# A change to a kernel

A Trainium2 kernel in raw Bass. Each change is traced through the code before it is run; then its result is given, and at the end why.

## The inputs

From the reference program:

~~~python
D_MODEL = 2048
BATCH = 1
SEQ = 512
DEPTH = 1
DEC_BATCH = 8
DEC_SEQ = 4
PAST_LEN = 4096
PAGE_SIZE = 128
HEAD_DIM = 128
N_META = 16
H_ATT = D_MODEL // 256
H_CONV = D_MODEL // 512
H_MLSTM = D_MODEL // 512
D_ATT = H_ATT * HEAD_DIM
D_CONV = H_CONV * HEAD_DIM
D_MLSTM = H_MLSTM * HEAD_DIM
D_MIX = D_ATT + D_CONV + D_MLSTM
CONV_WIDTH = 3
D_FF = 4 * D_MODEL
Q_BLOCK = 128
CHUNK = 128
D_IN = 3 * D_ATT + 3 * D_CONV + 4 * D_MLSTM + 2 * H_MLSTM
ALPHA = (2 * DEPTH) ** 0.25
BETA_INIT = (8 * DEPTH) ** -0.25
SB_SCALE = HEAD_DIM ** -0.5
SB_BIAS_INIT = -6.0
MLSTM_K_SCALE = HEAD_DIM ** -0.5
LN_EPS = 1e-5
RMS_EPS = 1e-6
kernel_name = 'hymba_sb_conv_mlstm_step'
_drawn_inputs = setup_inputs
def setup_inputs(seed: int = 0) -> dict:
    key = jax.random.key(seed)
    ks = jax.random.split(key, 23)
    f32 = jnp.float32
    n_pages = PAST_LEN // PAGE_SIZE
    n_phys = (DEC_BATCH * n_pages * 5) // 4
    def nrm(k, shape, scale=1.0):
        return jax.random.normal(k, shape, f32) * scale
    page_table = jax.random.permutation(ks[4], n_phys)[: DEC_BATCH * n_pages]
    page_table = page_table.reshape(DEC_BATCH, n_pages).astype(jnp.int32)
    return {
        'x_prompt': nrm(ks[0], (BATCH, SEQ, D_MODEL)),
        'x_sample': nrm(ks[1], (DEC_BATCH, DEC_SEQ, D_MODEL)),
        'cache_k': nrm(ks[2], (DEPTH, n_phys, PAGE_SIZE, H_ATT, HEAD_DIM)),
        'cache_v': nrm(ks[3], (DEPTH, n_phys, PAGE_SIZE, H_ATT, HEAD_DIM)),
        'page_table': page_table,
        'state_conv': nrm(ks[5], (DEPTH, DEC_BATCH, CONV_WIDTH - 1, D_CONV)),
        'state_C': nrm(ks[6], (DEPTH, DEC_BATCH, H_MLSTM, HEAD_DIM, HEAD_DIM), 0.1),
        'state_n': nrm(ks[7], (DEPTH, DEC_BATCH, H_MLSTM, HEAD_DIM), 0.1),
        'state_m': nrm(ks[8], (DEPTH, DEC_BATCH, H_MLSTM)),
        'meta_tokens': nrm(ks[9], (N_META, D_MODEL)),
        'w_in': nrm(ks[10], (DEPTH, D_MODEL, D_IN), D_MODEL ** -0.5),
        'sb_bias': SB_BIAS_INIT + nrm(ks[22], (DEPTH, H_ATT), 0.1),
        'conv_w': nrm(ks[11], (DEPTH, CONV_WIDTH, D_CONV), CONV_WIDTH ** -0.5),
        'b_i': nrm(ks[12], (DEPTH, H_MLSTM), 0.1),
        'b_f': 3.0 + nrm(ks[13], (DEPTH, H_MLSTM), 0.5),
        'g_mix': 1.0 + nrm(ks[14], (DEPTH, D_MIX), 0.05),
        'w_out': nrm(ks[15], (DEPTH, D_MIX, D_MODEL), BETA_INIT * D_MIX ** -0.5),
        'ln1_g': 1.0 + nrm(ks[16], (DEPTH, D_MODEL), 0.05),
        'ln1_b': nrm(ks[17], (DEPTH, D_MODEL), 0.02),
        'w_up': nrm(ks[18], (DEPTH, D_MODEL, D_FF), D_MODEL ** -0.5),
        'w_down': nrm(ks[19], (DEPTH, D_FF, D_MODEL), BETA_INIT * D_FF ** -0.5),
        'ln2_g': 1.0 + nrm(ks[20], (DEPTH, D_MODEL), 0.05),
        'ln2_b': nrm(ks[21], (DEPTH, D_MODEL), 0.02),
    }
def setup_inputs(seed=0):
    import zlib
    import numpy as np
    out = dict(_drawn_inputs(seed))
    spreads = {}
    factors = {'ln1_b': 2.687, 'ln2_b': 2.772}
    for name, (base, spread) in spreads.items():
        noise = np.random.default_rng([zlib.crc32(name.encode()), seed]).standard_normal(out[name].shape)
        drawn = base * np.exp(spread * noise) if base else spread * noise
        out[name] = __import__('jax').numpy.asarray(drawn.astype(out[name].dtype))
    for name, factor in factors.items():
        out[name] = (out[name] * factor).astype(out[name].dtype)
    return out
~~~

## The kernel

This version passes the check below. Parts that the changes do not touch are left out, as marked.

~~~python
import math
from contextlib import ExitStack
import concourse.bass as bass
from concourse import mybir
F32 = mybir.dt.float32
F32R = mybir.dt.float32r
I32 = mybir.dt.int32
ALU = mybir.AluOpType
ACT = mybir.ActivationFunctionType
P = 128
D = 2048
KT = D // P
# ... lines 13 to 15 left out
NB, NQ = 8, 4
NS = NB * NQ
T = TP + NS
HALF = T // 2
NTT = 5
TAIL = T - 4 * P
# ... lines 22 to 25 left out
HA, HC, HM = 8, 4, 4
HD = 128
NPAGE, PAGE = 32, 128
# ... lines 29 to 37 left out
COL_GATE = U_GATE * HD
class Chain:
    def __init__(self, eng, sem, base=0):
        self.eng, self.sem, self.base, self.n = eng, sem, base, 0
    def __call__(self, ins):
        self.n += 1
        ins.then_inc(self.sem, 1)
        self.eng.wait_ge(self.sem, self.base + self.n)
# ... lines 46 to 61 left out
NJ = HA // 2
# ... lines 63 to 65 left out
CK = 4
# ... lines 67 to 92 left out
def value_issue(m):
    n = value_before(m)
    return TAIL_SLOT - 2 if m in (LAST, LAST + 1) else (-1 if n is None else n // 2) + LAG
# ... lines 96 to 103 left out
def phase_project(nc, dram, keep):
    ident, qs, o_dec = (keep[x] for x in ("ident", "qs", "o_dec"))
# ... lines 106 to 109 left out
    with ExitStack() as ctx:
        def sb(name, shape, dt=F32):
            return ctx.enter_context(nc.sbuf_tensor("prj_" + name, shape, dt))
        def sem(name):
            keep["prj_sems"].append(nc.alloc_semaphore("prj_" + name))
            return keep["prj_sems"][-1]
# ... lines 116 to 146 left out
        G = ps("G", [P, 4, 512])
        S = ps("S", [P, 2, 512])
        O, X = ps("O", [P, 512]), ps("X", [P, 512])
        BANKS = [G[:, i, :] for i in range(4)] + [S[:, 0, :], S[:, 1, :], O[:, :], X[:, :]]
        x_in = [sem(f"x_in{i}") for i in range(NTT)]
        raw_full = [sem(f"raw_full{i}") for i in range(RAW)]
        stored = [sem(f"stored{i}") for i in range(STAGE)]
        k_in = [sem(f"k_in{i}") for i in range(2)]
        v_in = [sem(f"v_in{i}") for i in range(VR)]
        (x_ps, xh_done, xl_done, scratch_out, hi_done, lo_done, unit0_done, chunk_done, evac_done, consts, small_in, pages_in,
         table_in, kt_done, q_done, qk_done, p_done, dve, a_done, aT_ps, aT_done, av_done, o_copied, oT_ps,
         o_taken, gate_in, gate_dve, gate_act, gate_ps, gate_out, att_in) = (sem(x) for x in (
             "x_ps xh_done xl_done scratch_out hi_done lo_done unit0_done chunk_done evac_done consts small_in pages_in "
             "table_in kt_done q_done qk_done p_done dve a_done aT_ps aT_done av_done o_copied oT_ps "
             "o_taken gate_in gate_dve gate_act gate_ps gate_out att_in").split())
        v_in += [sem(f"v_last{i}") for i in range(EXTRA)]
# ... lines 163 to 172 left out
        def load_w(eng, n):
            if n >= RAW:
                eng.wait_ge(lo_done, n - RAW + 1)
            if gate_chunk(n):
                k0 = 8 * (n - QCHUNK)
                src = w_in[:, k0:k0 + 8, COL_GATE + 8 - P:COL_GATE + 8]
                out = flat(raw[n % RAW][:, :, :]).rearrange("p (k n) -> p k n", k=8)
            else:
                p, part = pair_and_part(n)
                src = w_in[:, CK * part:CK * part + CK, 2 * P * p:2 * P * (p + 1)]
                out = raw[n % RAW][:, :, :]
            eng.dma_start(out, src).then_inc(raw_full[n % RAW], 16)
        @block.sync
        def _(sp):
# ... lines 187 to 198 left out
            def load_v(m):
                if value_before(m) is not None:
# ... lines 201 to 205 left out
                for q in range(2):
                    src = dram["cache_v"][0][page_of(sp, dram, pages, b * NPAGE + 8 * (2 * half + q) + s)].rearrange("a t h d -> (a t) (h d)")
                    sp.dma_start(value(m, q), src).then_inc(v_in[value_slot(m)], 16)
# ... lines 209 to 218 left out
            def load_heads():
                sp.wait_ge(kt_done, NB * NSTEP)
                sp.dma_start(bias8, every_partition(dram["sb_bias"], HA)).then_inc(att_in, 16)
                for h in range(2):
                    for j, u in enumerate((U_Q, U_K, U_V)):
                        is_stored(sp, u + h)
                        sp.dma_start(keep["heads"][h][j], dram["prj_scratch"][u + h]).then_inc(att_in, 16)
# ... lines 226 to 257 left out
            sp.wait_ge(att_in, 112)
# ... lines 259 to 262 left out
        def _(po):
            G_ = nc.gpsimd
            G_.memset(ident[:, :], 0.0).then_inc(consts, 1)
            po.wait_ge(consts, 1)
            G_.affine_select(out=ident[:, :], in_=ident[:, :], compare_op=ALU.not_equal, fill=1.0, base=0,
# ... lines 268 to 322 left out
        def _(pe):
            mm, tr = nc.tensor.matmul, nc.tensor.transpose
            pe.wait_ge(consts, 2)
            for t, (t0, r) in enumerate(TT):
                pe.wait_ge(x_in[t], 32 if t in (0, 4) else 16)
                for g in range(4):
# ... lines 329 to 332 left out
                    for k in range(4):
                        last = tr(BANKS[n % 8][:, k * r:(k + 1) * r], x_nat[t][0:r, (4 * g + k) * P:(4 * g + k + 1) * P],
                                  ident[0:r, 0:r])
# ... lines 336 to 394 left out
            def turn(b, half):
# ... lines 396 to 400 left out
                for s in range(4):
                    last = tr(X[:, s * P:(s + 1) * P], prob[:, (4 * half + s) * P:(4 * half + s + 1) * P], ident[:, :])
                last.then_inc(aT_ps, 1)
            def turn_output(b):
                pe.wait_ge(o_copied, b + 1)
                pe.wait_ge(aT_done, min(2 * b + 4, 2 * NB))
                for g in range(2):
                    last = tr(X[:, g * HD:(g + 1) * HD], o_sb[:, g * HD:(g + 1) * HD], ident[:, :])
                last.then_inc(oT_ps, 1)
            def turn_gates():
# ... lines 411 to 413 left out
                for n, row in enumerate((gap, drop)):
                    for t, (t0, r) in enumerate(TT):
                        tr(S[0:r, 0, 64 * n + HM * t:64 * n + HM * (t + 1)], row[:, t0:t0 + r], ident[0:HM, 0:HM])
                tr(S[0:NB, 0, 32:32 + HM], small[:, 64:64 + NB], ident[0:HM, 0:HM]).then_inc(gate_ps, 1)
# ... lines 418 to 435 left out
        def _(ac):
# ... lines 437 to 444 left out
            for x in stage:
                A(x[:, 0:NMETA], ident[:, 0:NMETA], ACT.Copy, scale=0.0)
# ... lines 447 to 545 left out
        def _(dv):
# ... lines 547 to 584 left out
            def take_output(b):
                dv.wait_ge(oT_ps, b + 1)
                for g in range(2):
                    src = X[:, g * HD:(g + 1) * HD].rearrange("p (j c) -> p j c", j=NJ)[:, :, NQ * g:NQ * (g + 1)]
                    ins = V.tensor_copy(o_dec[:, g:HA:2, NQ * b:NQ * (b + 1)], src)
# ... lines 590 to 646 left out
def phase_mix(nc, dram, keep, rest):
    ident, ones, o_dec, g_mix, hT = keep["ident"], keep["ones"], keep["o_dec"], keep["g_mix"], keep["hT"]
    w_raw, wh0, wl0 = rest["raw"], rest["wh0"], rest["wl0"]
    prj = dram["prj_scratch"]
    with ExitStack() as ctx:
        def sb(name, shape, dt=F32):
            return ctx.enter_context(nc.sbuf_tensor("mix_" + name, shape, dt))
        def sem(name):
            return ctx.enter_context(nc.semaphore("mix_" + name))
# ... lines 656 to 658 left out
        heads = keep["heads"] + [att[h % 2] for h in range(2, HA)]
        cnv = [[sb(f"cnv{s}{j}", [P, T]) for j in range(3)] for s in range(2)]
        mls = [[sb(f"mls{s}{j}", [P, T]) for j in range(4)] for s in range(2)]
        kvn = [sb(f"kvn{i}", [P, 2, NTT, HD]) for i in range(2)]
# ... lines 663 to 698 left out
        kn = [kvn[i][:, 1, :, :] for i in range(2)]
        hn, vwp = kvn[0][:, 0, :, :], kvn[1][:, 0, :, :]
# ... lines 701 to 703 left out
        sq = [x[:, 0:TM] for x in att[0] + att[1]] + [m_row[:, i, 0:TM] for i in range(HM)] + [x[:, 0:TM] for x in mls[0][2:4]]
        sd, rs = [mls[0][0][:, 0:HALF_M], keep["sd_late"]], mls[0][1][:, 0:HALF_M]
        pick = sb("pick", [P, 63])
        ident_r = sb("ident_r", [P, P], F32R)
        rs_hi, rs_lo = sb("rs_hi", [P, HALF_M], F32R), sb("rs_lo", [P, HALF_M], F32R)
        eps = sb("eps", [P, 1])
        G = [ps(f"G{i}", [P, 2, 512]) for i in range(2)]
        B4, B5, B6, B7 = (ps(f"B{i}", [P, 512]) for i in range(4, 8))
        S45 = [B4, B5]
        AT = [G[0][:, i, :] for i in range(2)]
        KV = [G[1][:, i, :] for i in range(2)]
        N = [G[0][:, t // 3, t % 3 * (HD + 1):(t % 3 + 1) * (HD + 1)] for t in range(NTT)]
        H4 = G[0][:, 1, 2 * (HD + 1):2 * (HD + 1) + TAIL]
        BEFORE = 6
        def new_state(m, b):
            if m < HM - 1 or b >= BEFORE:
                bank = G[0][:, b // 4 if m < HM - 1 else 0, :]
            else:
                bank = (B5, B6)[b // 4]
            return bank[:, b % 4 * P:(b % 4 + 1) * P]
        SCORE = [B4[:, 0:512], B6[:, 0:wide[1]], B4[:, 0:wide[2]], B5[:, 0:wide[3]], B5[:, 64:64 + TAIL]]
        att_in = [sem(f"att_in{i}") for i in range(2)]
        cnv_in = [sem(f"cnv_in{i}") for i in range(2)]
        c0_in = [sem(f"c0_in{i}") for i in range(2)]
        kv_out = [sem(f"kv_out{i}") for i in range(2)]
        mls_in = [sem(f"mls_in{i}") for i in range(2)]
        (small_in, state_in, consts, w_in, state_ps, state_taken, cols_taken, rows_in, kvT_done, kv_act, s_done, p_done, a_done,
# ... lines 731 to 742 stand in the diff
        nc.clear_and_free_semaphores(keep["prj_sems"])
# ... lines 744 to 749 stand in the diff
        def _(sp):
            sp.dma_start(cstate[:, :], dram["state_conv"][0].rearrange("b j d -> (b j) d")).then_inc(state_in, 16)
            sp.dma_start(n0nat[:, :, :], dram["state_n"][0]).then_inc(state_in, 16)
            def load_att(h):
                if h >= 4:
                    sp.wait_ge(s_done, NTT * (h - 1))
                for j, u in enumerate((U_Q, U_K, U_V)):
                    sp.dma_start(att[h % 2][j][:, :], prj[u + h]).then_inc(att_in[h % 2], 16)
            def load_cnv(c):
                if c >= 2:
                    sp.wait_ge(conv_done, c - 1)
                for j, u in enumerate((U_BC, U_CC, U_XC)):
                    sp.dma_start(cnv[c % 2][j][:, :], prj[u + c]).then_inc(cnv_in[c % 2], 16)
            def load_mls(m):
                if m >= 2:
                    sp.wait_ge(num_ps, m - 1)
                    sp.wait_ge(h_done, m - 1)
                for j, u in enumerate((U_MQ, U_MK, U_MV, U_MO)):
                    sp.dma_start(mls[m % 2][j][:, :], prj[u + m]).then_inc(mls_in[m % 2], 16)
            def load_state(m):
                if m >= 2:
                    sp.wait_ge(m_out, 64 * (m - 1))
                sp.dma_start(c0[m % 2][:, :, :], dram["state_C"][0, :, m].rearrange("b v k -> v b k")).then_inc(c0_in[m % 2], 16)
            for h in range(2, 4):
                load_att(h)
            for m in range(2):
                load_mls(m)
                load_state(m)
            for c in range(2):
                load_cnv(c)
            rows = dram["gate_scratch"]
            for m in range(HM):
                sp.dma_start(m_row[:, m, :], every_partition(rows[m, 0:T], T)).then_inc(rows_in, 16)
                sp.dma_start(sbc[:, m, :], every_partition(rows[m, T:T + NS], NS)).then_inc(rows_in, 16)
            for u in range(2):
                sp.dma_start(w_raw[:, u, :, :], dram["w_out"][0][:, u * P:(u + 1) * P].rearrange("(k p) n -> p k n", p=P))\
                    .then_inc(w_in, 16)
            for h in range(4, HA):
                load_att(h)
            for n in range(2, HM):
                load_cnv(n)
                load_mls(n)
                load_state(n)
            sp.wait_ge(w_in, 32)
        @block.tensor
        def _(pe):
            mm, tr = nc.tensor.matmul, nc.tensor.transpose
            def turn_states():
                pe.wait_ge(state_in, 32)
                for c in range(HC):
                    tr(B7[:, 128 + c * 2 * NB:128 + (c + 1) * 2 * NB], cstate[:, c * P:(c + 1) * P], ident[0:2 * NB, 0:2 * NB])
                for m in range(HM):
                    last = tr(B7[:, 192 + m * NB:192 + (m + 1) * NB], n0nat[:, m, :], ident[0:NB, 0:NB])
                last.then_inc(state_ps, 1)
            def natural(v_T, k_T, v_bank, k_bank, tails):
# ... lines 805 to 813 stand in the diff
                t = ORDER[n]
                q_T, k_T, v_T = heads[h]
                bank = S45[i % 2]
                if n == 1:
                    pe.wait_ge(short_done, h + 1)
                elif i >= 2:
                    pe.wait_ge(p_done, i - 1)
                if n == 0:
                    if h >= 2:
                        pe.wait_ge(att_in[h % 2], 48 * (h // 2))
                    mm(bank[0:TAIL, 0:4 * P], q_T[:, 4 * P:T], k_T[:, 0:4 * P], start=True, stop=True)
                    short = S45[(i + 1) % 2][0:TAIL, 0:TAIL]
                    if i > 0:
                        pe.wait_ge(p_done, i)
                    else:
                        pe.wait_ge(unseen_done, 1)
                    mm(short, q_T[:, 4 * P:T], k_T[:, 4 * P:T], start=True, stop=False)
                    last = mm(short, ident_r[0:TAIL, 0:TAIL], unseen_tail[:, :], start=False, stop=True)
                else:
                    w = (t + 1) * P
                    if t > 0:
                        mm(bank[:, 0:w - P], q_T[:, t * P:w], k_T[:, 0:w - P], start=True, stop=True)
                    mm(bank[:, w - P:w], q_T[:, t * P:w], k_T[:, w - P:w], start=True, stop=False)
                    last = mm(bank[:, w - P:w], ident_r[:, :], unseen[:, :], start=False, stop=True)
                last.then_inc(s_done, 1)
            def turn(i):
                h, n = divmod(i, NTT)
# ... lines 841 to 845 left out
                if n == 0:
                    pe.wait_ge(kv_act, h + 1)
                    mm(B6[:, 320:320 + NS], along_row(tn[0:TAIL, h:h + 1], P), ident[0:TAIL, NMETA:TAIL], start=True, stop=True)
                for k in range(t + 1):
                    kr = TT[k][1]
                    last = tr(AT[i % 2][0:kr, k * r:(k + 1) * r], attn[i % 3][0:r, k * P:k * P + kr], ident[0:r, 0:r])
                last.then_inc(aT_ps, 1)
            def weigh(i):
                h, n = divmod(i, NTT)
                t = ORDER[n]
                r = TT[t][1]
                pe.wait_ge(aT_done, i + 1)
                if n == 0:
                    pe.wait_ge(kv_act, h + 1)
                if n == 1 and h > 0:
                    pe.wait_ge(o_free, h)
                elif n == 1:
                    pe.wait_ge(state_taken, 1)
                out = B6[:, 256:256 + TAIL] if t == 4 else B7[:, t * P:(t + 1) * P]
                for k in range(t + 1):
                    kr = TT[k][1]
                    aT = attnT4[0:kr, k, :] if t == 4 else attnT[n % 2][0:kr, k, :]
                    last = mm(out, kvn[h % 2][0:kr, 0, k, :], aT, start=(k == 0), stop=(k == t))
                last.then_inc(o_ps, 1)
            for i in range(ITEMS + 3):
                h, n = divmod(i, NTT)
                if i < ITEMS:
                    scores(i)
                if i == 1:
                    turn_states()
                if 0 <= i - 2 < ITEMS:
                    turn(i - 2)
                if i < ITEMS and n == 0:
# ... lines 879 to 885 stand in the diff
            pe.wait_ge(tail_done, HA)
            def begin(m):
                q_T, k_T, v_T, o_T = mls[m % 2]
                pe.wait_ge(mls_in[m % 2], 64 * (m // 2 + 1))
                if m > 0:
                    pe.wait_ge(c0_copied, m)
                natural(v_T, k_T, KV[0], KV[1], B6)
            def similar(m, k):
                q_T, k_T, v_T, o_T = mls[m % 2]
                k0, kr = TT[k]
                if k == 0:
                    mm(SCORE[0], k_T[:, 0:P], q_T[:, 0:512], start=True, stop=True)
                    return mm(B5[:, 0:NMETA], k_T[:, 0:P], q_T[:, 512:TP], start=True, stop=True)
                end = T if k == 4 else TP
                return mm(SCORE[k][0:kr, :], k_T[:, k0:k0 + kr], q_T[:, k0:end], start=True, stop=True)
            def turn_state(m):
                pe.wait_ge(c0_in[m % 2], 16 * (m // 2 + 1))
                for b in range(NB):
                    last = tr(KV[b // 4][:, b % 4 * P:(b % 4 + 1) * P], c0[m % 2][:, b, :], ident[:, :])
                last.then_inc(c0_ps, 1)
            def gather(m):
                if m > 0:
                    pe.wait_ge(head_done, m)
                pe.wait_ge(w_done, NTT * (m + 1))
                v = vn[m % 2]
                for t, (t0, r) in enumerate(TT):
                    if t < 4:
# ... lines 913 to 925 left out
            def turn_head(m):
                pe.wait_ge(hn_done, m + 1)
                for t, (t0, r) in enumerate(TT):
                    last = tr(H4 if t == 4 else B7[:, t0:t0 + r], hn[0:r, t, :], ident[0:r, 0:r])
# ... lines 930 to 990 left out
            for c in range(HC):
                last = tr(B4[0:2 + 2 * NB, c * P:(c + 1) * P], cnew[:, c, :], ident[:, :])
# ... lines 993 to 995 left out
            for h in range(KT):
                if h >= len(SPREAD):
                    pe.wait_ge(norm_done, h - len(SPREAD) + 1)
# ... lines 999 to 1004 left out
        def _(ac):
            A = nc.scalar.activation
            step = Chain(ac, act)
            def sigmoid(i):
# ... lines 1009 to 1018 left out
                if t == 4:
                    bias, bias_off = bias_tail[:, h:h + 1], bias_tail_not[:, h:h + 1]
                    A(seen[:, 4 * P:T], S45[(i + 1) % 2][0:r, 0:TAIL], ACT.Sigmoid, bias=bias8[0:r, h:h + 1], scale=SCALE).then_inc(short_done, 1)
# ... lines 1022 to 1027 left out
                        ins = A(kept[:, 0:w - P], bank[0:r, 0:w - P], ACT.Sigmoid, bias=bias_not[0:r, h:h + 1], scale=-SCALE)
                ins.then_inc(p_done, 1)
            def copy_aT(i):
                h, n = divmod(i, NTT)
                t = ORDER[n]
                r = TT[t][1]
                bank = AT[i % 2]
                ac.wait_ge(aT_ps, i + 1)
                if t == 4:
                    if h > 0:
                        ac.wait_ge(o_ps, NTT * (h - 1) + 1)
                    A(attnT4[:, 0:4, :], bank[:, 0:4 * r].rearrange("p (k r) -> p k r", k=4), ACT.Copy)
                    A(attnT4[0:r, 4, :], bank[0:r, 4 * r:5 * r], ACT.Copy).then_inc(aT_done, 1)
                else:
                    if i >= 3:
                        ac.wait_ge(o_ps, i - 1 if n >= 3 else i - 2)
                    A(attnT[n % 2][:, 0:t + 1, :], bank[:, 0:(t + 1) * P].rearrange("p (k r) -> p k r", k=t + 1),
                      ACT.Copy).then_inc(aT_done, 1)
            A(ident_r[:, :], ident[:, :], ACT.Copy)
            A(unseen_tail[:, :], keep["mask_tail"], ACT.Copy)
            A(unseen[:, :], keep["mask_lt"], ACT.Copy).then_inc(unseen_done, 1)
            ac.wait_ge(cols_taken, 1)
            for i in range(ITEMS + 3):
                h, n = divmod(i, NTT)
                if i < ITEMS:
                    sigmoid(i)
                if 0 <= i - 2 < ITEMS:
                    copy_aT(i - 2)
# ... lines 1056 to 1065 stand in the diff
                    ac.wait_ge(o_ps, NTT * h)
                    A(hT[:, h - 1, 0:512], B7[:, :], ACT.Copy).then_inc(o_free, 1)
            ac.wait_ge(o_ps, NTT * HA)
            A(hT[:, HA - 1, 0:512], B7[:, :], ACT.Copy).then_inc(o_free, 1)
            def square(h):
                if h >= len(sq):
                    ac.wait_ge(sq_ps, 1)
                A(sq[h % len(sq)], hT[:, h, NMETA:T], ACT.Square).then_inc(sq_done, 1)
            def exponentials(m, places):
                for n in places:
                    k = ML_ORDER[n]
                    x = w[m % 2][k][0:TT[k][1], :]
                    ac.wait_ge(e_arg, NTT * m + n + 1)
                    A(x, x, ACT.Exp).then_inc(e_done, 1)
            for m in range(HM):
                v, k_nat, wm = vn[m % 2], kn[m % 2], w[m % 2]
                ac.wait_ge(kvT_done, HA + m + 1)
# ... lines 1083 to 1089 stand in the diff
                A(k_nat[0:TAIL, 4, :], B6[0:TAIL, HD:2 * HD], ACT.Copy).then_inc(kv_act, 1)
                exponentials(m, range(NTT) if m == 0 else range(2, NTT))
                if m == 0:
                    ac.wait_ge(tail_done, HA)
                if m in (1, 2):
                    for h in range(3 * (m - 1), 3 * m):
                        square(h)
                if m == 2:
                    ac.wait_ge(w_in, 32)
                    A(wh0[:, :, :], w_raw[:, 0, :, :], ACT.Copy).then_inc(w_hi0, 1)
                if m == HM - 1:
                    ac.wait_ge(consts, 3)
                    A(own[:, 0:1], eps[:, 0:1], ACT.Sqrt)
                    ac.wait_ge(conv_done, 2)
                    for h in range(6, 10):
                        square(h)
                ac.wait_ge(c0_ps, m + 1)
                if m > 0:
                    ac.wait_ge(num_ps, m)
                for n in range(2):
                    ins = A(c0T[:, 4 * n:4 * n + 4, 0:HD], KV[n].rearrange("p (b v) -> p b v", b=4), ACT.Copy)
                ins.then_inc(c0_copied, 1)
                ac.wait_ge(e_done, NTT * (m + 1))
                ac.wait_ge(kv_act, HA + m + 1)
                ac.wait_ge(w_done, NTT * m + 2)
# ... lines 1115 to 1121 stand in the diff
                    A(vwp[0:kr, k, :], v[0:kr, k, 0:HD], ACT.Copy, scale=wm[k][0:kr, last_col:last_col + 1])
                for b in range(NB):
                    col = NMETA + NQ * b + NQ - 1
                    ins = A(vws[:, b, :], v[0:TAIL, 4, 0:HD], ACT.Copy, scale=wm[4][0:TAIL, col:col + 1])
                ins.then_inc(vw_done, 1)
                if m == HM - 1:
                    ac.wait_ge(conv_done, HC - 1)
                    ac.wait_ge(h_done, HM - 1)
                    for h in (10, 12, 13, 14):
                        square(h)
                    ac.wait_ge(conv_done, HC)
                    square(11)
                if m + 1 < HM:
                    exponentials(m + 1, range(2))
                ac.wait_ge(den_done, m + 1)
                if m > 0:
                    ac.wait_ge(h_ps, m)
                for t, (t0, r) in enumerate(TT):
                    ins = A(hn[0:r, t, :], N[t][0:r, 0:HD], ACT.Copy, scale=inv[0:r, t:t + 1])
                ins.then_inc(hn_done, 1)
            ac.wait_ge(h_done, HM)
            square(KT - 1)
            ac.wait_ge(sq_ps, KT // 4)
            for c in range(2):
                A(sd[c], G[1][:, c, 0:HALF_M], ACT.Sqrt, scale=1.0 / HD, bias=eps[:, 0:1]).then_inc(sd_done, 1)
            ac.wait_ge(rs_done, 1)
            A(rs_hi[:, :], rs, ACT.Copy).then_inc(sd_done, 1)
# ... lines 1149 to 1151 left out
        def _(dv):
            V = nc.vector
            step = Chain(dv, dve)
            step(V.tensor_copy(cols[:, :], keep["cols"]))
            V.tensor_scalar(bias_not[:, :], bias8, -1.0, None, ALU.mult)
            step(V.tensor_copy(gap_col[:, :], not_prompt))
            step(V.tensor_scalar(bias_tail[:, :], bias8[0:TAIL, :], gap_col[:, :], None, ALU.add))
            V.tensor_scalar(bias_tail_not[:, :], bias_tail[:, :], -1.0, None, ALU.mult).then_inc(cols_taken, 1)
            V.memset(qsc[:, :, :], 0.0)
            V.memset(dens[:, :], 1.0)
            for i in range(2):
                V.memset(vn[i][:, :, HD:HD + 1], 1.0)
            step(V.memset(left[:, 0:1], 1.0))
            def stick(i):
                h, n = divmod(i, NTT)
                t = ORDER[n]
                r = TT[t][1]
                w = T if t == 4 else (t + 1) * P
                p, a = prob[i % 2][0:r, :], attn[i % 3][0:r, :]
                dv.wait_ge(p_done, i + 1)
                own_keys = slice(4 * P, T) if t == 4 else slice(w - P, w)
                step(V.tensor_scalar(a[:, own_keys], p[:, own_keys], -1.0, 1.0, ALU.mult, ALU.add))
                newest_first = a[:, 0:w][:, ::-1]
                step(V.tensor_tensor_scan(left[0:r, 1:w + 1], newest_first, newest_first, 1.0, ALU.mult, ALU.bypass))
                if t == 4:
                    V.tensor_copy(tn[:, h:h + 1], left[0:r, T:T + 1])
                V.tensor_tensor(a[:, 0:w], p[:, 0:w], left[0:r, 0:w][:, ::-1], ALU.mult).then_inc(a_done, 1)
            for i in range(ITEMS + 4):
# ... lines 1180 to 1185 stand in the diff
                    V.tensor_copy(n0T[:, :, :], B7[:, 192:192 + HM * NB].rearrange("p (m b) -> p m b", m=HM)).then_inc(state_taken, 1)
                if n == 3 and h < HA:
                    dv.wait_ge(o_ps, NTT * h + 1)
                    step(V.tensor_tensor(own[:, :], o_dec[:, h, :], B6[:, 320:320 + NS], ALU.mult))
                    V.tensor_copy(hT[:, h, 512:TP], B6[:, 256:256 + NMETA])
                    V.tensor_tensor(hT[:, h, TP:T], own[:, :], B6[:, 256 + NMETA:256 + TAIL], ALU.add).then_inc(tail_done, 1)
            us = sext[:, :].rearrange("p (b j) -> p b j", b=NB)
            step(V.memset(uext[:, 0:2], 0.0))
            def convolve(c):
                bc, cc, xc = cnv[c % 2]
                dv.wait_ge(cnv_in[c % 2], 48 * (c // 2 + 1))
                V.tensor_tensor(uext[:, 2:2 + TP], cc[:, 0:TP], xc[:, 0:TP], ALU.mult)
                V.tensor_copy(us[:, :, 0:2], csT[:, c, :].rearrange("p (b j) -> p b j", b=NB))
                step(V.tensor_tensor(us[:, :, 2:2 + NQ], cc[:, TP:T].rearrange("p (b q) -> p b q", b=NB),
                                     xc[:, TP:T].rearrange("p (b q) -> p b q", b=NB), ALU.mult))
                V.tensor_copy(cnew[:, c, 0:2], uext[:, TP:TP + 2])
                V.tensor_copy(cnew[:, c, 2:2 + 2 * NB].rearrange("p (b j) -> p b j", b=NB), us[:, :, NQ:NQ + 2])
                ys = y[:, TP:T].rearrange("p (b q) -> p b q", b=NB)
                for j in range(3):
                    tap = convw[:, c, j:j + 1]
                    if j == 0:
                        V.tensor_scalar(y[:, 0:TP], uext[:, 0:TP], tap, None, ALU.mult)
                        step(V.tensor_scalar(ys, us[:, :, 0:NQ], tap, None, ALU.mult))
                    else:
                        V.scalar_tensor_tensor(y[:, 0:TP], uext[:, j:j + TP], tap, y[:, 0:TP], ALU.mult, ALU.add)
                        step(V.scalar_tensor_tensor(ys, us[:, :, j:j + NQ], tap, ys, ALU.mult, ALU.add))
                V.tensor_tensor(hT[:, HA + c, :], bc[:, :], y[:, :], ALU.mult).then_inc(conv_done, 1)
# ... lines 1213 to 1275 left out
            for m in range(HM):
                if m == 0:
                    dv.wait_ge(aT_ps, ITEMS - 1)
# ... lines 1279 to 1296 left out
            dv.wait_ge(w_hi0, 1)
# ... lines 1298 to 1309 left out
            for h in range(KT):
                x = hT[:, h, NMETA:NMETA + HALF_M]
                dv.wait_ge(bc_ps, h + 1)
                V.scalar_tensor_tensor(x, x, g_mix[:, h:h + 1], SPREAD[h % len(SPREAD)][:, 0:HALF_M], ALU.mult, ALU.mult)\
                    .then_inc(norm_done, 1)
        @block.gpsimd
        def _(po):
            G_ = nc.gpsimd
            step = Chain(po, pool)
            same = mask_tail_le[:, :].rearrange("p (g j) -> p g j", j=NQ)
            step(G_.memset(mask_tail_le[:, :], 1.0))
            step(G_.affine_select(out=same, in_=same, compare_op=ALU.is_ge, fill=0.0, base=0,
                                  pattern=[[-NQ, TAIL // NQ], [0, NQ]], channel_multiplier=1))
            step(G_.affine_select(out=same, in_=same, compare_op=ALU.is_ge, fill=0.0, base=NQ - 1,
                                  pattern=[[NQ, TAIL // NQ], [0, NQ]], channel_multiplier=-1))
            step(G_.memset(mask_tail_le[0:NMETA, 0:NMETA], 1.0))
            step(G_.affine_select(out=mask_tail_le[:, :], in_=mask_tail_le[:, :], compare_op=ALU.is_ge, fill=0.0, base=0,
                                  pattern=[[1, TAIL]], channel_multiplier=-1))
            step(G_.memset(mask_le[:, :], 1.0))
            step(G_.affine_select(out=mask_le[:, :], in_=mask_le[:, :], compare_op=ALU.is_ge, fill=0.0, base=0,
                                  pattern=[[1, P]], channel_multiplier=-1))
            po.sem_inc(consts, 1)
            G_.memset(ones[:, :], 1.0).then_inc(consts, 1)
            with nc.allow_non_contiguous_dma("a few hundred words"):
                po.dma_start(g_mix[:, :], dram["g_mix"][0].rearrange("(k p) -> p k", p=P)).then_inc(small_in, 16)
                for c in range(HC):
                    po.dma_start(convw[:, c, :], dram["conv_w"][0, :, c * P:(c + 1) * P].rearrange("j p -> p j"))\
                        .then_inc(small_in, 16)
            G_.memset(eps[:, :], RMS_EPS).then_inc(consts, 1)
            G_.memset(pick[:, :], 0.0).then_inc(consts, 1)
            po.wait_ge(consts, 4)
# ... lines 1341 to 1350 stand in the diff
                if m == HM - 1:
                    po.wait_ge(cout_done, 1)
                    po.dma_start(dram["conv_prompt"][0, 0], cout[0:2, :]).then_inc(m_out, 16)
                    po.dma_start(dram["conv_sample"][0].rearrange("b j d -> (b j) d"), cout[2:2 + 2 * NB, :]).then_inc(m_out, 16)
                po.wait_ge(head_done, m + 1)
                po.dma_start(dram["C_sample"][0, :, m].rearrange("b v k -> v b k"), c0[m % 2][:, :, :]).then_inc(m_out, 16)
                po.dma_start(dram["C_prompt"][0, 0, m], cpr[:, :]).then_inc(m_out, 16)
                po.dma_start(dram["n_prompt"][0, 0, m:m + 1, :], npr[:, :]).then_inc(m_out, 16)
# ... lines 1359 to 1365 stand in the diff
    return bass.AP(bank.tensor, bank.offset, [bank.ap[0], [0, 2], bank.ap[1]])
COMBO = 4 * KH * HALF_M
COMBO_AT = (0, 8, 4, 12, 6, 10, 2)
HEADS = [*range(HA, KT), *range(HA)]
EARLY = 8
CENTRE_AT = EARLY + 2
NSUB = 6
NPASS = 2 * KT
LN0_AT = KT + 2
def centred_at(u):
    n = 3 * (u - CENTRE_AT)
    return range(n, min(n + 3, KT - 1)) if u >= CENTRE_AT else range(0)
def second_half(j):
    return range(2 * (j - 1), 2 * j) if 1 <= j <= KH else range(0)
def phase_out(nc, dram, keep, big):
    ones, hT = keep["ones"], big["y"]
    xh, xl, raw, ring_h, ring_l = (big[x] for x in ("xh", "xl", "raw", "ring_h", "ring_l"))
    y = hT
    with ExitStack() as ctx:
        rooms = [[big["at"] + place * COMBO, big["at"] + (place + 2) * COMBO] for place in (2, 6, 10)]
        def sb(name, shape, dt=F32):
            size = 4 * math.prod(shape[1:])
            room = next(r for r in rooms if r[0] + size <= r[1])
            tensor = nc.alloc_sbuf_tensor_at("out_" + name, shape, dt, offset=room[0])
            room[0] += -(-size // 32) * 32
            return tensor
        fourth_h, fourth_l = sb("fourth_h", [P, KH, P], F32R), sb("fourth_l", [P, KH, P], F32R)
# ... lines 1393 to 1397 left out
        def sem(name):
            return ctx.enter_context(nc.semaphore("out_" + name))
# ... lines 1400 to 1407 left out
        ident, g_mix, sd_late = keep["ident"], keep["g_mix"], keep["sd_late"]
        G = big["G"]
        R, SQ = G[3], G[2]
        SPREAD = [x[:, i, 0:HALF_M] for x in (R, SQ) for i in range(2)]
        raw_full = [sem(f"raw_full{i}") for i in range(2)]
        xr_in = [sem(f"xr_in{i}") for i in range(2)]
        (hi_done, lo_done, unit_done, y_done, consts, small_in,
         hh_done, hl_done, total_done, shift_done, c_done, c2_done, c2_ps, sd1_done,
         x1_done, acc_done, stat_done, sub_done, mul_done, bc_ps, norm_done, dve) = (sem(x) for x in (
             "hi_done lo_done unit_done y_done consts small_in "
             "hh_done hl_done total_done shift_done c_done c2_done c2_ps sd1_done "
             "x1_done acc_done stat_done sub_done mul_done bc_ps norm_done dve").split())
# ... lines 1420 to 1422 left out
        def _(sp):
            w_out = dram["w_out"][0].rearrange("(k p) n -> p k n", p=P)
            w_up = dram["w_up"][0].rearrange("(k p) n -> p k n", p=P)
            def load_w(n):
                src, u = (w_out, n % KT) if n < NPASS else (w_up, n - NPASS)
                for i, ks in enumerate(HALF_K):
                    sp.wait_ge(lo_done, 2 * (n - 2) + i + 1)
                    sp.dma_start(raw[n % 2][:, ks, :], src[:, ks, u * P:(u + 1) * P]).then_inc(raw_full[n % 2], 16)
# ... lines 1431 to 1466 left out
        def _(pe):
# ... lines 1468 to 1482 left out
            def spread(h):
                if h >= len(SPREAD):
                    pe.wait_ge(norm_done, h - len(SPREAD) + 1)
# ... lines 1486 to 1488 left out
            def early_mean(c):
                if c == 0:
                    pe.wait_ge(norm_done, KT)
# ... lines 1492 to 1539 left out
        def _(ac):
# ... lines 1541 to 1547 left out
            def split(n):
                for i in range(2):
                    split_part(n, i)
# ... lines 1551 to 1571 left out
            split(1)
            A(ident_r[:, :], ident[:, :], ACT.Copy)
# ... lines 1574 to 1576 left out
            for j in range(NPASS - 1):
                split(j + 2)
                c, u = divmod(j, KT)
                for h in second_half(j):
                    ac.wait_ge(norm_done, h + 1)
# ... lines 1582 to 1610 left out
        def _(dv):
# ... lines 1612 to 1617 left out
            def split(n):
                for i in range(2):
                    split_part(n, i)
# ... lines 1621 to 1668 left out
            split(1)
            V.reciprocal(rs[:, HALVES[1]], sd_late).then_inc(stat_done, 1)
            for j in range(NPASS - 1):
# ... lines 1672 to 1684 left out
                split(j + 2)
                for h in second_half(j):
                    x = hT[:, h, HALVES[1]]
                    dv.wait_ge(bc_ps, h + 1)
                    V.scalar_tensor_tensor(x, x, g_mix[:, h:h + 1], SPREAD[h % len(SPREAD)], ALU.mult, ALU.mult).then_inc(norm_done, 1)
# ... lines 1690 to 1729 left out
def phase_ff(nc, dram, keep, big):
    xh, xl, raw, ring_h, ring_l, y, G = (big[x] for x in ("xh", "xl", "raw", "ring_h", "ring_l", "y", "G"))
    ident, base, region = keep["ident"], keep["base"], big["at"]
# ... lines 1733 to 1741 left out
    W = HALF_M
    Q = [raw[i // 2][:, KH * (i % 2):KH * (i % 2) + KH, :] for i in range(4)]
    all_raw = keep["raw"][:, :, :, :].rearrange("p a k n -> p (a k n)")
    with ExitStack() as ctx:
        def sem(name):
            return ctx.enter_context(nc.semaphore("ff_" + name))
# ... lines 1748 to 1766 left out
        COMBOS = 7
        PLACE = (6, 3, 4, 2, 0, 1, 5)
        made = [base[:, KT * T - 4 * W:KT * T + 4 * W], over("made1", [P, 8 * W], U_AT)[:, :]]
        split = [[base[:, (2 * i + j) * COMBOS * W:(2 * i + j + 1) * COMBOS * W] for j in range(2)] for i in range(2)]
# ... lines 1771 to 1785 left out
        X = [[G[2 * i + d // 2][:, d % 2, :] for d in range(DOWN)] for i in range(2)]
# ... lines 1787 to 1796 left out
        raw_full = [sem(f"raw_full{i}") for i in range(4)]
        five_full = [sem(f"five_full{i}") for i in range(7)]
        spilled = [sem(f"spilled{i}") for i in range(2)]
        win_in = [sem(f"win_in{i}") for i in range(COMBOS)]
        y_in = [sem(f"y_in{i}") for i in range(2)]
        (hi_done, lo_done, up_done, sum_done, copied, added, relu_done, positive, uh_done, low_done, down_ps, y_done, turned,
         sums_made, combo_hi, combo_lo, y_out, small_in, sample_ps, end_act, end_dve, end_pool, dve, stored, first_made,
         made_here) = (
            sem(x) for x in ("hi_done lo_done up_done sum_done copied added relu_done positive uh_done low_done down_ps y_done turned "
                             "sums_made combo_hi combo_lo y_out small_in sample_ps end_act end_dve end_pool dve stored first_made made_here".split()))
# ... lines 1807 to 1863 left out
        def _(sp):
# ... lines 1865 to 1885 left out
            def spill(b):
# ... lines 1887 to 1889 left out
                for j in range(2):
                    sp.dma_start(dram["u_scratch"][chunk, j, :, :, k, :].rearrange("c p t -> p c t"),
                                 split[i][j].rearrange("p (c t) -> p c t", c=COMBOS)).then_inc(spilled[i], 16)
# ... lines 1893 to 2133 left out
        def _(ac):
            A = nc.scalar.activation
            def high(n, src, wide=True):
# ... lines 2137 to 2142 left out
                A(ring(ring_h, n, wide), src, ACT.Copy).then_inc(hi_done, 1)
# ... lines 2144 to 2190 left out
            def combos_high(b):
# ... lines 2192 to 2197 left out
                A(split[i][0].bitcast(F32R), combos(b), ACT.Copy).then_inc(combo_hi, 1)
# ... lines 2199 to 2236 left out
            A(ident_a, ident[:, :], ACT.Copy, scale=ALPHA).then_inc(end_act, 1)
# ... lines 2238 to 2255 left out
        def _(dv):
            V = nc.vector
            def low(n, src, wide=True):
                dv.wait_ge(hi_done, n + 1)
                V.tensor_tensor(ring(ring_l, n, wide), src, ring(ring_h, n, wide).bitcast(F32), ALU.subtract).then_inc(lo_done, 1)
# ... lines 2261 to 2353 left out
            for g in range(NUP):
# ... lines 2355 to 2370 left out
                V.tensor_tensor(split[half_of(b - 1)][1].bitcast(F32R), combos(b - 1), split[half_of(b - 1)][0], ALU.subtract).then_inc(combo_lo, 1)
# ... lines 2372 to 2377 left out
            def to_y(out, src):
                V.scalar_tensor_tensor(out, src, 1.0 / ALPHA, out, ALU.mult, ALU.add).then_inc(y_done, 1)
# ... lines 2380 to 2489 left out
        def _(po):
# ... lines 2491 to 2507 left out
            for i in range(2):
                G_.tensor_tensor(part_sum[:, NS * i:NS * (i + 1)], ident[:, 2 * NS * i:2 * NS * i + NS], ident[:, 2 * NS * i + NS:2 * NS * (i + 1)],
# ... lines 2510 to 2512 left out
def phase_mlp(nc, dram, keep):
    with ExitStack() as ctx:
# ... lines 2515 to 2525 left out
        big["G"] = [ctx.enter_context(nc.psum_tensor(f"big_G{i}", [P, 2, 512], F32)) for i in range(4)]
# ... lines 2527 to 2536 left out
def program(nc, dram):
    with ExitStack() as ctx:
# ... lines 2539 to 2546 left out
        keep = {
            "ident": sb("ident", [P, P]), "base": base, "small": small, "ones": small[:, 0:P], "hT": hT,
            "qs": small[:, qs_at:dec_at].rearrange("p (h n) -> p h n", h=HA),
            "o_dec": small[:, dec_at:2 * TM].rearrange("p (h n) -> p h n", h=HA),
            "heads": [[base[:, heads_at + (3 * s + j) * T:heads_at + (3 * s + j + 1) * T] for j in range(3)] for s in range(2)],
# ... lines 2552 to 2586 left out
~~~

## The check

Each version is built for the chip and then run in the instruction-level simulator with its race detector on. The run must end, and the outputs must be finite and agree with the reference within bounds. A version can fail by a data race, a semaphore race, a deadlock, NaN or inf, wrong values, a read of memory that it has not written, or a refusal by the build. The simulator fills memory that was never written with NaN and refuses most reads of bytes that still belong to an earlier tile. The race detector takes semaphore waits and drains, with what follows from them, as order. Queue order serves between TensorE's matmuls and transposes, except in the row-tile case below; on another engine it does not order a compute instruction's write after an earlier compute instruction's read, whatever the distance. It also counts as data races, when nothing orders them, two engines on one PSUM bank and 32-partition quadrant, reads included; two matmuls from different row tiles of one tiling mode into one bank and quadrant; and two Pool instructions in which different Q7 cores both read or both write the same 16 partitions, the cores being counted from each operand's start partition. A wait on an engine's compute instruction covers its earlier compute instructions. Most reads of SBUF or PSUM bytes last written under another tensor's name are refused, padding included.

## Change 1, to the kernel above

~~~diff
--- before.py
+++ after.py
@@ -731,12 +731,12 @@
          aT_ps, aT_done, o_ps, o_free, tail_done, dve, act, pool, cnew_ps, cout_done, conv_done,
          c0_ps, c0_copied, sml_ps, w_done, qsc_done, num_ps, den_done, hn_done, h_ps, h_done, vw_done,
          cp_ps, cs_ps, head_done, e_arg, e_done, m_out, sq_done, sq_ps, sd_done, rs_done, bc_ps,
-         norm_done, w_hi0, unseen_done, short_done) = (sem(x) for x in (
+         norm_done, w_hi0, unseen_done, short_done, k_turned) = (sem(x) for x in (
              "small_in state_in consts w_in state_ps state_taken cols_taken rows_in kvT_done kv_act s_done p_done a_done "
              "aT_ps aT_done o_ps o_free tail_done dve act pool cnew_ps cout_done conv_done "
              "c0_ps c0_copied sml_ps w_done qsc_done num_ps den_done hn_done h_ps h_done vw_done "
              "cp_ps cs_ps head_done e_arg e_done m_out sq_done sq_ps sd_done rs_done bc_ps "
-             "norm_done w_hi0 unseen_done short_done").split())
+             "norm_done w_hi0 unseen_done short_done k_turned").split())
         SPREAD = (G[1][:, 0, :], G[1][:, 1, :], B5, B6)
         SQ_ORDER = (*range(11), 12, 13, 14, 11, 15)
         GROUP_AT = [max(SQ_ORDER.index(h) for h in range(4 * i, 4 * i + 4)) + 1 for i in range(KT // 4)]
@@ -744,6 +744,7 @@
         block = ctx.enter_context(nc.Block(no_gpsimd_drain=True))
         HALVES = [slice(0, HALF_M), slice(HALF_M, TM)]
         ORDER = (4, 0, 1, 2, 3)
+        KV_OUT = 16 * 9
         ML_ORDER = (0, 4, 1, 2, 3)
         ITEMS = NTT * HA
         @block.sync
@@ -805,9 +806,10 @@
                 for t in range(4):
                     tr(v_bank[:, t * P:(t + 1) * P], v_T[:, t * P:(t + 1) * P], ident[:, :])
                 for n, src in enumerate((v_T, k_T)):
-                    tr(tails[0:TAIL, n * P:(n + 1) * P], src[:, 4 * P:T], ident[:, :])
-                for t in range(4):
-                    last = tr(k_bank[:, t * P:(t + 1) * P], k_T[:, t * P:(t + 1) * P], ident[:, :])
+                    last = tr(tails[0:TAIL, n * P:(n + 1) * P], src[:, 4 * P:T], ident[:, :])
+                if k_bank is not None:
+                    for t in range(4):
+                        last = tr(k_bank[:, t * P:(t + 1) * P], k_T[:, t * P:(t + 1) * P], ident[:, :])
                 last.then_inc(kvT_done, 1)
             def scores(i):
                 h, n = divmod(i, NTT)
@@ -879,7 +881,7 @@
                     q_T, k_T, v_T = heads[h]
                     if h > 0:
                         pe.wait_ge(tail_done, h)
-                    natural(v_T, k_T, KV[0], KV[1], B6)
+                    natural(v_T, k_T, KV[0], None, B6)
                 if i >= 3:
                     weigh(i - 3)
             pe.wait_ge(o_free, HA)
@@ -1056,10 +1058,9 @@
                 if i < ITEMS and n == 0:
                     ac.wait_ge(kvT_done, h + 1)
                     if h >= 2:
-                        ac.wait_ge(kv_out[h % 2], 96 * (h // 2))
+                        ac.wait_ge(kv_out[h % 2], KV_OUT * (h // 2))
                         ac.wait_ge(o_ps, NTT * (h - 1))
                     out = kvn[h % 2]
-                    A(out[:, 1, 0:4, :], KV[1][:, :].rearrange("p (t d) -> p t d", t=4), ACT.Copy)
                     A(out[:, 0, 0:4, :], KV[0][:, :].rearrange("p (t d) -> p t d", t=4), ACT.Copy)
                     A(out[0:TAIL, :, 4, :], B6[0:TAIL, 0:2 * HD].rearrange("p (n d) -> p n d", n=2), ACT.Copy).then_inc(kv_act, 1)
                 if n == 3 and h > 0:
@@ -1083,7 +1084,7 @@
                 if m >= 2:
                     ac.wait_ge(cs_ps, m - 1)
                 else:
-                    ac.wait_ge(kv_out[m], 96 * HA // 2)
+                    ac.wait_ge(kv_out[m], KV_OUT * HA // 2)
                 A(v[:, 0:4, 0:HD], KV[0][:, :].rearrange("p (t d) -> p t d", t=4), ACT.Copy)
                 A(v[0:TAIL, 4, 0:HD], B6[0:TAIL, 0:HD], ACT.Copy)
                 A(k_nat[:, 0:4, :], KV[1][:, :].rearrange("p (t d) -> p t d", t=4), ACT.Copy)
@@ -1115,7 +1116,7 @@
                 if m > 0:
                     ac.wait_ge(cs_ps, m)
                 else:
-                    ac.wait_ge(kv_out[1], 96 * HA // 2)
+                    ac.wait_ge(kv_out[1], KV_OUT * HA // 2)
                 for k in range(NTT):
                     kr = NMETA if k == 4 else P
                     last_col = TP - 1 - TT[k][0]
@@ -1180,6 +1181,11 @@
                 h, n = divmod(i, NTT)
                 if i < ITEMS:
                     stick(i)
+                if i < ITEMS and n == 1:
+                    if h >= 2:
+                        dv.wait_ge(att_in[h % 2], 48 * (h // 2))
+                        dv.wait_ge(kv_out[h % 2], KV_OUT * (h // 2))
+                    V.transpose(kvn[h % 2][:, 1, 0:4, :].rearrange("p t d -> p (t d)"), heads[h][1][:, 0:4 * P]).then_inc(k_turned, 1)
                 if i == 0:
                     dv.wait_ge(state_ps, 1)
                     V.tensor_copy(csT[:, :, :], B7[:, 128:128 + HC * 2 * NB].rearrange("p (c n) -> p c n", c=HC))
@@ -1341,10 +1347,16 @@
             G_.memset(pick[:, 31:32], 1.0).then_inc(consts, 1)
             for h in range(HA):
                 po.wait_ge(kv_act, h + 1)
+                po.wait_ge(k_turned, h + 1)
                 for n, name in ((1, "k"), (0, "v")):
                     prompt, sample = dram[name + "_prompt"][0, 0], dram[name + "_sample"][0]
                     src = kvn[h % 2]
-                    po.dma_start(prompt[0:512, h, :].rearrange("(t p) d -> p t d", p=P), src[:, n, 0:4, :]).then_inc(kv_out[h % 2], 16)
+                    if n == 1:
+                        for a in range(4):
+                            po.dma_start(prompt[0:512, h, 32 * a:32 * (a + 1)].rearrange("(b i) j -> i b j", i=32),
+                                         src[32 * a:32 * (a + 1), 1, 0:4, :].rearrange("p t (c j) -> p (t c) j", j=32)).then_inc(kv_out[h % 2], 16)
+                    else:
+                        po.dma_start(prompt[0:512, h, :].rearrange("(t p) d -> p t d", p=P), src[:, n, 0:4, :]).then_inc(kv_out[h % 2], 16)
                     po.dma_start(prompt[512:TP, h, :], src[0:NMETA, n, 4, :]).then_inc(kv_out[h % 2], 16)
                     po.dma_start(sample[:, :, h, :].rearrange("b q d -> (b q) d"), src[NMETA:TAIL, n, 4, :]).then_inc(kv_out[h % 2], 16)
             for m in range(HM):
@@ -1359,7 +1371,7 @@
                 po.dma_start(dram["n_sample"][0, :, m, :], nsm[:, :]).then_inc(m_out, 16)
                 po.wait_ge(m_out, 64 * m + 64 + (32 if m == HM - 1 else 0))
             for i in range(2):
-                po.wait_ge(kv_out[i], 96 * HA // 2)
+                po.wait_ge(kv_out[i], KV_OUT * HA // 2)
 def cell(x, k, c):
     return x[2 * (k // KH) + c][:, k % KH, :]
 def twice(bank):
~~~

### Trace

1. The diff, hunk by hunk.
 - A new semaphore `k_turned`, in both the tuple and the string.
 - `KV_OUT = 16 * 9` replaces 96 per head.
 - `natural` skips the four k transposes when `k_bank is None`; `last` is taken from the tails.
 - The attention call passes `None` in place of `KV[1]`.
 - ACT drops its copy of `KV[1]` into `kvn[.][:, 1, 0:4, :]` and waits with `KV_OUT`.
 - Two later ACT waits use `KV_OUT * HA // 2`.
 - DVE gains `V.transpose` from `heads[h][1][:, 0:512]` into `kvn[h % 2][:, 1, 0:4, :]` at n == 1.
 - Pool waits on `k_turned` and writes the first 512 rows of k_prompt with four DMAs per head.
 - The last Pool waits use `KV_OUT`.

2. Names and semaphore totals. The tuple ends "short_done, k_turned" and the string ends likewise, so unpacking matches. Per head, Pool issues for k 4 + 1 + 1 = 6 DMAs and for v 3, which is 9, each adding 16: 144 = `KV_OUT`. Each `kv_out[i]` serves 4 heads, total 576; `KV_OUT * HA // 2` = 144 * 8 // 2 = 576. For h = 2 the wait is 144, for h = 6 it is 432. Head h's DMAs on a parity are issued only after `kv_act` h + 1, which follows ACT's wait for head h - 2's stores, so no later increment can fill an earlier count. The sums agree.

3. What the DVE transpose yields. The Trainium skill's Vector page says it transposes 32x32 blocks only. Input is k_T, [128 d, 512 tokens]. Either each block is transposed in place, so out[32a + i, 32b + j] = in[32a + j, 32b + i], or the whole tensor would be transposed, which DVE cannot do. So partition 32a + i, column 32b + j holds k_T[d = 32a + j, token = 32b + i]. The DMA for a: destination `prompt[0:512, h, 32a:32a+32].rearrange("(b i) j -> i b j", i=32)` indexes (i, b, j) to token 32b + i, d 32a + j. Source `src[32a:32a+32, 1, 0:4, :]` with `p t (c j) -> p (t c) j` indexes p = i, (t c) = b with column 128t + 32c + j = 32b + j. The two agree element by element. Shapes are [32, 16, 32] on both sides, and (t c) merges since t's step is 128 = 4 * 32 elements.

4. Legality of the operands. Output view: `kvn[.][:, 1, 0:4, :]` of a tile [P, 2, NTT, HD], with t and d contiguous, so `p t d -> p (t d)` gives [128, 512]. The input is `heads[h][1]`, F32 [128, T] sliced to 512: for h = 0, 1 a slice of `base`; for others `att[h % 2][1]`, indexed as `att[h % 2][j][:, :]`. Dtype: scores uses these in a matmul with `ident_r` of F32R in the same accumulation, and the allocation of `att` is left out. `natural` transposes k_T with an F32 `ident`, and the DMA loads from prj. If att were F32R with bitcasts, the transpose would differ in dtype name only; the printed lines do not settle it. Both dims are multiples of 32. Whether 4-byte dtype is accepted by this DVE transpose, the Trainium skill does not say beyond the 32x32 array; the bf16 row is merely a timing. Both operands start at partition 0, so no quadrant matter arises. The DMA's SBUF side takes partitions only from dim 0, as the DMA page asks, and last-dim runs are 32 contiguous words on both sides, 128 bytes.

5. Who else touches kvn[.][:, 1, 0:4, :]? Writers: DVE at head h; readers: Pool's DMAs. ACT writes `out[0:TAIL, :, 4, :]`, which covers t = 4 only, so bytes are disjoint from DVE's. Write-after-read against the stores of head h - 2: DVE waits `kv_out[h % 2]` at 144 * (h // 2). For h = 2 that is 144, all nine. Read by Pool: `k_turned` >= h + 1. Then the mLSTM phase: ACT writes `k_nat = kn[m]` after `kv_out[m]` >= 576, which follows the DMAs and thus DVE's write. `vwp` is kvn[1][:, 0], after 576 too. Closed by those waits.

6. Does the DVE read of heads[h][1] race with reloading? SP's `load_att(h)` for h >= 4 waits `s_done, NTT * (h - 1)`. For h = 4 that is 15: all scores for heads 0..2 issued, so att[0] from head 2 is free of PE score reads. Formerly PE also read k_T in `natural` for head 2, at i = 10, before later scores. Now DVE reads att[0][1] for head 2 at loop i = 11, after `stick(11)`. Is that read done before `s_done` = 15? Scores of item 14 (i = 14) need `p_done, i - 1` = 13 and nothing from DVE directly. Which chain reaches DVE? PE's order: scores(14) comes after turn(11) in iteration 13, and turn(i)'s lines are partly left out but must wait `a_done` >= 12 to read `attn[11 % 3]`. That is `stick(11)`, whose last instruction increments `a_done` just before the transpose. So it does not cover the transpose. Iteration 14: scores(14) runs before turn(12), which would wait for stick(12).

7. Other paths to cover it. ACT's sigmoid(i) writes `prob[i % 2]`, so it waits on `a_done` for item i - 2 (lines left out). For scores(14), `p_done` 13 means sigmoid(12), needing a_done 11. Scores(14) also follows turn(11), a_done 12. Other PE waits before item 14: weigh(10) needs `aT_done` 11; `tail_done` for natural of head 2 is 2, DVE's n == 3 of loop i = 8 or later; none of these pass loop 11's transpose. `s_done` 15 increments at scores(14)'s completion. So is SP's DMA into att[0][1] unordered against DVE's transpose of head 2?

8. Check for DVE's tail block: at "n == 3 and h < HA" the h is divmod(i); `tail_done` 3 fires in DVE loop i = 13, after the transpose. PE waits on it in natural for head 3 at i = 15 (`tail_done, h` = 3), after scores(15). Too late for s_done 15, which is met by scores(14). `kv_out` waits by ACT for head 4 come at i = 20. `load_att(4)` on SP waits for nothing else, apart from earlier unrelated loads. SP waits in load_mls and load_state for m >= 2 come after. The left-out lines of turn and sigmoid could carry another count, but the naturals they need are stick(11) and stick(12); a wait for `a_done` 13 would be required before scores(14) on PE, while turn(12) follows it.

9. Could `p_done` reach further through ACT? Sigmoid(12) writes prob[0], last read by stick(10). Sigmoid(13) is not required by scores(14): `p_done` 13 is sigmoids 0..12. The copy_aT of item 10 precedes it. None reaches stick(12). For h = 5, `s_done` 20 and DVE loop 16 give the same gap by period five; heads 6 and 7 repeat it. The detector counts semaphores, so timing slack of three items is no order.

10. Remaining places. `V.transpose` follows `stick`; no same-engine reader. Bank `KV[1]` in attention now goes unused until mLSTM, which still writes it with `k_bank` set. The tails' `last` follows the v transposes in PE order, so `kvT_done` covers both banks. `unseen` deadlock: DVE waits `kv_out` 144 at i = 11, which needs kv_act 1 and k_turned 1 of head 0, long issued.

11. Weighing. Values, counts and shapes come out right. The exposed access is the reload of `att[h % 2][1]` against the DVE read two heads earlier: the s_done wait covers only PE's reads, and a_done covers stick(11), not the transpose behind it. The forecast is a data race, with doubt from left-out waits in turn and sigmoid.

Verdict before the run: it fails with a data race (chance of passing: 23 in 100).

### Result

The version failed with a data race.

~~~text
RaceCondition: Single-core race (core 0)
WRITE(mix_att01) without proper synchronization with prior op READ(mix_att01) which is DVE instruction #371, but this WRITE is only synchronized with DVE instructions through #370. The current op is SDMA packets on HWDGE queue of SP (qSPDynamicHW) engines 0,1,2,3,4,5,6,7,8,9,10,11,12,13,14,15 (#326 on engine 0).
Prior Instruction I-16617 : DVE StreamTranspose wait:S[mix_kv_out0]>=144 out=[dt.float32@mix_kvn0_set+640:[[1280, 128], [1, 512]]] in=[dt.float32@mix_att01_set:[[560, 128], [1, 512]]]  update:S[mix_k_turned]++1
Current Instruction I-14829 :  SP DMACopy out=[dt.float32@mix_att01_set:[[560, 128], [1, 560]]] in=[dt.float32@prj_scratch_set+860160:[[560, 128], [1, 560]]] queue=qSPDynamicHW mode=Copy oob_is_err=True cce_op=AluOpType.bypass single_packet=False ant_dge_precooked=True  update:S[mix_att_in0]+=16
~~~

## Trying a fix

Steps 6 and 7 found this. DVE #371 is head 2's `V.transpose`, reading `mix_att01`; SP's DMA (#326 on engine 0) is `load_att(4)` overwriting it, ordered only through DVE #370. `load_att(h)` must also wait for head `h - 2`'s transpose, which is `k_turned` at `h - 1`.

~~~diff
--- before.py
+++ after.py
@@ -755,4 +755,5 @@
                 if h >= 4:
                     sp.wait_ge(s_done, NTT * (h - 1))
+                    sp.wait_ge(k_turned, h - 1)
                 for j, u in enumerate((U_Q, U_K, U_V)):
                     sp.dma_start(att[h % 2][j][:, :], prj[u + h]).then_inc(att_in[h % 2], 16)
~~~

Heads 4 to 7 wait for counts 3 to 6, each reached by the transpose of head `h - 2`, which needs no later load, so no cycle appears. The later `square` writes into `att` follow `tail_done` at `HA`, behind every transpose. What remains is a hidden fault: the block layout seen by the four k DMAs, the fp32 transpose, or a left-out reader of those buffers. Chance of passing: 86 in 100.

The patched version passed the check.

The run confirms the diagnosis and the repair in the simulator; the patched version was not run on a chip. The patch cures the fault: the reload now waits on the semaphore that the transposing instruction itself raises, and the k transposes stay on DVE. The wait stands before all three loads, so the q and v buffers, which the transpose does not read, are held back along with the k buffer. The printed code shows no other place to mend.

## Why change 1 failed

The rule is the check's: semaphore waits, with what follows from them, make order. A wait on an engine's compute instruction covers its earlier compute instructions, not the one behind it.

In the passing kernel the k transposes ran on PE inside `natural`, before the scores that `load_att` waits for, so `s_done` covered them.

The Trainium skill's architecture page calls unsynchronised access to the same memory a real hazard, so on a chip a late DVE could transpose head 4's keys into head 2's `k_prompt`.

The trace in hindsight. The forecast was right, and by the real cause. Step 6 decided it by finding that the wait reaches `stick(11)` but not the transpose behind it, and step 7 by finding no other path; both hold. They rested in part on left-out waits of `turn` and `sigmoid`, and the message bears out their reach. Step 4's doubt about the dtype is settled for the simulator: the message shows a float32 StreamTranspose, and the patched version passes. That pass also supports the block layout of step 3 and the counts of 144 and 576. No second fault showed.

To carry over. When a read of a reloaded buffer moves to another engine, check that the reload's wait covers the new reader itself, not merely the instruction before it on that engine.
